# A change to a kernel

A Trainium2 kernel in raw Bass. Each change is traced through the code before it is run; then its result is given, and at the end why.

## The inputs

From the reference program:

~~~python
D_MODEL = 1024
BATCH = 1
SEQ = 512
DEPTH = 2
HEAD_DIM = 64
N_Q_HEADS = 8
N_KV_HEADS = 2
GQA_GROUP = N_Q_HEADS // N_KV_HEADS
WINDOW = 128
ROPE_THETA = 10000.0
RET_HEADS = 4
RET_QK_DIM = 128
RET_V_DIM = 2 * RET_QK_DIM
RET_CHUNK = 128
RET_THETA = 10000.0
D_FF = 4 * D_MODEL
EPS = 1e-6
ATT_Q = N_Q_HEADS * HEAD_DIM
ATT_KV = N_KV_HEADS * HEAD_DIM
RET_QK = RET_HEADS * RET_QK_DIM
RET_V = RET_HEADS * RET_V_DIM
SPLIT_SIZES = (ATT_Q, ATT_KV, ATT_KV, RET_QK, RET_QK, RET_V, RET_V, D_MODEL, D_MODEL)
W_IN = sum(SPLIT_SIZES)
SPLIT_POINTS = tuple(int(v) for v in np.cumsum(SPLIT_SIZES)[:-1])
CHUNK = 64
Q_BLOCK = 128
ATT_HEADS = 8
ATT_HEAD_DIM = 64
IDX_HEADS = 8
IDX_DIM = 64
TOPK_MAX = 256
ROPE_THETA_2 = 500000.0
ROPE_FRACTION_DIV = 4
GLA_HEADS = 4
GLA_DK = 128
GLA_DV = 256
GLA_GATE_RANK = 16
GLA_TAU = 16.0
D_FF_2 = 2816
CONV_WIDTH = 3
LN_EPS = 1e-5
DN_ALPHA = (2.0 * DEPTH) ** 0.25
DN_BETA = (8.0 * DEPTH) ** -0.25
IDXQ_WIDTH = IDX_HEADS * IDX_DIM
def setup_inputs(seed=0):
    out = dict(first_inputs(seed))
    for name, value in second_inputs(seed + 1).items():
        if name != "x":
            out[name + "_2"] = value
    return out
def setup_inputs(seed=0):
    import zlib
    import numpy as np
    out = dict(_drawn_inputs(seed))
    spreads = {}
    factors = {'sinks': 6.766,
     'gla_b_gate_2': 4.4,
     'gla_norm_g_2': 8.0,
     'b_mix_out_2': 2.699,
     'conv_b_2': 6.002}
    for name, (base, spread) in spreads.items():
        noise = np.random.default_rng([zlib.crc32(name.encode()), seed]).standard_normal(out[name].shape)
        drawn = base * np.exp(spread * noise) if base else spread * noise
        out[name] = __import__('jax').numpy.asarray(drawn.astype(out[name].dtype))
    for name, factor in factors.items():
        out[name] = (out[name] * factor).astype(out[name].dtype)
    return out
~~~

## The kernel

This version passes the check below. Parts that the changes do not touch are left out, as marked.

~~~python
from contextlib import ExitStack
import numpy as np
import concourse.bass as bass
from concourse import mybir
F32 = mybir.dt.float32
F32R = mybir.dt.float32r
I32 = mybir.dt.int32
ALU = mybir.AluOpType
ACT = mybir.ActivationFunctionType
AX = mybir.AxisListType.X
P = 128
D = 1024
S = 512
DEPTH = 2
KD = D // P
NB = S // P
# ... lines 17 to 27 left out
GLA_HEADS, GLA_DK, GLA_DV, GLA_RANK, GLA_TAU = 4, 128, 256, 16, 16.0
# ... lines 29 to 41 left out
def _stream(i):
# ... lines 43 to 61 left out
    for l in range(DEPTH):
        w = i["w_in_2"][l]
        aq, ak, av, iq, ik, iw, gq, gk, gv, glr, gr, ga, gb = np.split(
# ... lines 65 to 70 left out
        gvp, grp = _cols(gv), _cols(gr)
        out += [gvp[0]]
        for h in range(GLA_HEADS - 1):
            out += [gvp[h + 1], grp[h]]
        out += [grp[GLA_HEADS - 1]]
# ... lines 76 to 106 left out
CA = dict(ident=0, ones=128, decay=512, xi=1024, zeta=1536, mask=1540)
CB = dict(ident=0, ones=128, later=384, total=512, inv=514)
CW = 1796
# ... lines 110 to 151 left out
    def after(self, *names, own=True):
        need = {}
        for name in names:
            if name is None or (name not in self.marks and not self.marks.get("complete")):
                continue
            who, n = self.marks[name]
            need[who] = max(need.get(who, 0), n)
        if own:
            need[self.name] = self.n
        for who, n in need.items():
            if n > 0:
                self.eng.wait_ge(self.sems[who], n)
    def done(self, instruction, *name):
        instruction.then_inc(self.sem, 1)
        self.n += 1
        if name:
            self.marks[name if len(name) > 1 else name[0]] = (self.name, self.n)
def program(nc, stream, x_in, consts_in, rot_in, vec_in, wgate_in, pos_in, out, marks):
    ctx = ExitStack()
    with ctx:
# ... lines 172 to 189 left out
        CT = sb("ct", [P, CW])
        ROT = sb("rotary", [P, 2, S])
        VEC = sb("vec", [P, 2, VW])
        ST = sb("stats", [P, 108])
        WG = sb("w_gate", [32, S])
        PS = ctx.enter_context(nc.psum_tensor("ps", [P, 8, S], F32))
# ... lines 196 to 221 left out
        def at_b(l):
            n = DEPTH * NPA + NPB * l
            return dict(iq=n, misc=n + 2, q=n + 3, k=n + 5, v=n + 7, ga=n + 9, gq=n + 13, gk=n + 15, wa=n + 16,
                        gv=n + 19, gb=n + 27, wb=n + 31, wo=n + 35, ff=n + 39)
# ... lines 226 to 231 left out
        def _(sp):
# ... lines 233 to 247 left out
        def _(pool):
# ... lines 249 to 279 left out
        def pairs_a(l):
            out = []
            for i in range(16):
                n, j = i // 4, i % 4
                k0, nk = max(n - 1, 0), min(n + 1, 2)
                out.append(dict(nk=nk * P, q=AR[:, j, n * P:(n + 1) * P], k=AR[:, 4, k0 * P:(k0 + nk) * P],
                                v=lambda kb, k0=k0: AR[:, 5, (k0 + kb) * P:(k0 + kb + 1) * P],
                                mask=CT[:, 1796 - nk * P:1796], sink=2 * j,
# ... lines 288 to 290 left out
        def pairs_b(l):
            out = []
            for i in range(16):
                b, j = i // 4, i % 4
                out.append(dict(nk=(b + 1) * P, q=AR[:, j, b * P:(b + 1) * P], k=AR[:, 4 + j, 0:(b + 1) * P],
                                v=lambda kb, j=j: AR[:, 14 + kb, 2 * j * 64:(2 * j + 2) * 64],
                                mask=mask_b(b), sink=None,
                                ready=[("b", l, "roped", 7)] + [("read", "b", l, "av", p, m) for p in range(2) for m in range(2)],
# ... lines 299 to 313 left out
        def run(work, n=1):
            for _ in range(n):
                next(work, None)
# ... lines 317 to 335 left out
        def _(pe):
# ... lines 337 to 350 left out
            def gemm_tiles(n, kt, ms, xh, xl, ready, name, halves=False):
                s = n % 2
                pe.wait_ge(lo_ready, n + 3)
                for m in range(ms):
# ... lines 355 to 365 left out
                    bank_reader[b] = ("read",) + name(m)
# ... lines 367 to 369 left out
            def gemm(*args):
                for _ in gemm_tiles(*args):
                    pass
            def gemm_first(n, kt, ms, xh, xl, ready, name):
# ... lines 374 to 378 left out
                for k in range(kt):
                    T.after(ready(k), own=False)
                    for m in range(ms):
# ... lines 382 to 384 left out
                        if k == kt - 1:
                            T.done(mm, *name(m))
                            bank_reader[banks[m]] = ("read",) + name(m)
                marks[("panel", n)] = marks[name(ms - 1)]
            def gemm_tok(*args):
                for _ in tok_tiles(*args):
                    pass
            def tok_tiles(n, ready, name, halves=False):
                s = n % 2
                pe.wait_ge(lo_ready, n + 3)
                for t in range(NB):
                    if t % 2 == 0:
                        b = next_bank(name(t // 2))
                        T.after(bank_reader[b], own=False)
                    for k in range(KD):
                        if t == 0:
                            T.after(ready(k), own=False)
                        ps = PS[:, b, (t % 2) * 256:(t % 2) * 256 + 256]
                        xh, xl = XH[:, k, t * P:(t + 1) * P], XL[:, k, t * P:(t + 1) * P]
                        wh, wl = WH[:, s, k * 256:(k + 1) * 256], WL[:, s, k * 256:(k + 1) * 256]
                        pe.matmul(ps, xh, wh, start=(k == 0), stop=False)
                        pe.matmul(ps, xl, wh, start=False, stop=False)
                        mm = pe.matmul(ps, xh, wl, start=False, stop=(k == KD - 1))
                    if t % 2:
                        T.done(mm, *name(t // 2))
                        bank_reader[b] = ("read",) + name(t // 2)
                        if t == NB - 1:
                            marks[("panel", n)] = marks[name(1)]
                    if t % 2 or halves:
                        yield
            def tok_pair(n, name, ready, t, l):
                for p in range(2):
                    yield from tok_tiles(n + p, ready, lambda m: (t, l, name, p, m))
            def column_sums(src, kt, bank, ready, after, name):
                T.after(*after, own=False)
                for k in range(kt):
                    T.after(ready(k), own=False)
                    mm = pe.matmul(PS[:, bank, :], CT[:, 128:256], src(k), start=(k == 0), stop=(k == kt - 1))
                    T.done(mm, *name, k)
                marks[name] = marks[name + (kt - 1,)]
            def token_sums(acc, bank, ready, name):
                T.after(ready, bank_reader[bank], own=False)
                for c in range(NB):
                    mm = pe.matmul(PS[:, bank, c:c + 1], acc[:, c * P:(c + 1) * P], CT[:, 128:129], start=True, stop=True)
                T.done(mm, *name)
            def keep_clock(bank, n):
                T.after(bank_reader[bank], own=False)
                for _ in range(2 * n):
                    pe.matmul(PS[:, bank, 0:2 * P], CT[:, 128:256], CT[:, 0:256], start=True, stop=True)
            def spread(bank, ready, name):
                T.after(ready, bank_reader[bank], own=False)
                for c in range(NB):
                    mm = pe.matmul(PS[:, bank, c * P:(c + 1) * P], ST[:, 104 + c:105 + c].broadcast_to([P, P]), CT[:, 0:128],
# ... lines 438 to 446 left out
            def attention(pairs, l, t, fillers):
# ... lines 448 to 455 left out
                def transposes(i):
                    nk = pairs[i]["nk"]
                    T.after((t, l, "p", i), *[(t, l, "pt_read", i - 1)] if i else bank_reader[6:8], own=False)
                    for v in range(2):
                        for c in range(0, nk, P):
                            mm = pe.transpose(PS[:, 6 + v, c:c + P], probs(i, nk)[:, v, c:c + P], CT[:, 0:128])
# ... lines 462 to 473 left out
                run(fillers, pieces(t)[0])
                scores(2)
                for i in range(16):
# ... lines 477 to 479 left out
                    run(fillers, pieces(t)[i + 1])
# ... lines 481 to 483 left out
                for _ in fillers:
                    pass
# ... lines 486 to 492 left out
            def mixer_gemms(l, w, t, gates):
                ring[0] = 4
                for _ in gates:
                    pass
# ... lines 497 to 501 left out
            def ffn(l, t, ff, groups, kt, base_t, base_d, base_h, h_ready, behind_panel=None, behind_tile=None):
# ... lines 503 to 505 left out
                def first_up():
# ... lines 507 to 511 left out
                    for k, j in steps:
                        if j == 0:
                            T.after(h_ready(k), own=False)
# ... lines 515 to 519 left out
                def up(g, s):
                    n = up_panel(ff, g, per)
                    slot = (up_panel(ff, s if isinstance(g, int) else s + 2, per)) % 2
                    for p in range(2):
                        pe.wait_ge(lo_ready, n + p + 3)
                        if isinstance(g, int) and g == 0 and p == 0:
                            if l or t == "b":
                                pe.wait_ge(up_read, base_t)
                            for k in range(KD):
                                T.after(h_ready(k), own=False)
# ... lines 530 to 593 left out
            for l in range(DEPTH):
# ... lines 595 to 598 left out
                h_ready = lambda k: (t, l, "h_lo", k)
                gemm_first(w["q"], KD, 2, XH, XL, h_ready, lambda m: (t, l, "q", m))
                gemm(w["kv"], KD, 2, XH, XL, h_ready, lambda m: (t, l, "q", 4 + m))
                T.after("consts_a", own=False)
                gemm(w["q"] + 2, KD, 2, XH, XL, h_ready, lambda m: (t, l, "q", 2 + m))
                T.after(("read", t, l, "q", 5), bank_reader[6], own=False)
                for n in range(NB):
                    mm = pe.transpose(PS[:, 6, n * P:(n + 1) * P], AR[:, 18, n * P:(n + 1) * P], CT[:, 0:128])
                T.done(mm, t, l, "v_tok")
                def retention_tiles(p, halves=False):
                    return gemm_tiles(w["rq"] + p, KD, 2, XH, XL, h_ready, lambda m: (t, l, "rqk", 2 * p + m), halves)
                for _ in retention_tiles(0):
                    pass
                bank_reader[6] = (t, l, "v_read")
                def fillers():
                    for p in range(1, 4):
                        yield from retention_tiles(p, True)
                    for p in range(4):
                        yield from gemm_tiles(w["ga"] + p, KD, 2, XH, XL, h_ready, lambda m: (t, l, "ga", 2 * p + m), True)
                    yield from tok_tiles(w["rv0"], h_ready, lambda m: (t, l, "rv", 0, m), True)
# ... lines 619 to 624 left out
                def fillers():
                    for h in range(RET_HEADS):
                        yield from gemm_tiles(w["rv"] + 2 * h + 1, KD, 2, XH, XL, h_ready, lambda m: (t, l, "rg", h, m))
                        if h + 1 < RET_HEADS:
                            yield from tok_tiles(w["rv"] + 2 * h + 2, h_ready, lambda m: (t, l, "rv", h + 1, m))
# ... lines 630 to 633 left out
                fill = fillers()
                for h in range(RET_HEADS):
                    q, k, v = AR[:, 6 + h, :], AR[:, 10 + h, :], values_a(h).rearrange("p a (b e) -> p (a b) e", b=2)
                    run(fill)
                    T.after((t, l, "r_out_read", h - 1) if h else (t, l, "s_read", 15), own=False)
                    for c in range(NB):
# ... lines 640 to 642 left out
                    for c in range(NB):
                        mm = pe.transpose(PS[:, 5, c * P:(c + 1) * P], k[:, c * P:(c + 1) * P], CT[:, 0:128])
# ... lines 645 to 647 left out
                    run(fill)
                    T.after((t, l, "kz", h), ("read", t, l, "rv", h, 0), ("read", t, l, "rv", h, 1),
                            (t, l, "state", h - 1, 3) if h else (t, l, "pt_read", 15), own=False)
                    for c in range(NB - 1):
# ... lines 652 to 654 left out
                    run(fill, 2 if h + 1 < RET_HEADS else 1)
                    T.after((t, l, "rs_decayed", h), (t, l, "qx", h), (t, l, "state", h, 3), own=False)
                    for e in range(2):
                        for c in range(NB):
# ... lines 659 to 666 left out
                run(fill)
# ... lines 668 to 680 left out
            for l in range(DEPTH):
                w, t = at_b(l), "b"
                T.after("consts_b", own=False)
                h_ready = lambda k: (t, l, "x_lo", k)
                for i in range(3):
                    (gemm if i else gemm_first)(w["iq"] + i, KD, 2, XH, XL, h_ready, lambda m: (t, l, "q", tiles_b(i)[m]))
                T.after(("read", t, l, "q", 13), bank_reader[6], own=False)
                for n in range(NB):
                    mm = pe.transpose(PS[:, 6, n * P:(n + 1) * P], AR[:, 18, n * P:(n + 1) * P], CT[:, 0:128])
# ... lines 690 to 699 left out
                for i in range(3, 7):
                    work = gemm_tiles(w["iq"] + i, KD, 2, XH, XL, h_ready, lambda m: (t, l, "q", tiles_b(i)[m]))
                    for j in tiles_b(i):
                        run(work)
                        for u in dots_behind(j):
                            dots(u)
                    run(work)
                bank_reader[4] = bank_reader[5] = (t, l, "dots_read", 10)
                bank_reader[6] = bank_reader[7] = (t, l, "dots_read", 11)
                for _ in tok_pair(w["v"], "av", h_ready, t, l):
                    pass
                for p in range(2):
                    gemm(w["ga"] + p, KD, 2, XH, XL, h_ready, lambda m: (t, l, "ga", 2 * p + m))
                def fillers():
                    for p in range(2, 4):
                        yield from gemm_tiles(w["ga"] + p, KD, 2, XH, XL, h_ready, lambda m: (t, l, "ga", 2 * p + m), True)
                    for p in range(2):
                        yield from gemm_tiles(w["gq"] + p, KD, 2, XH, XL, h_ready, lambda m: (t, l, "gq", 2 * p + m), True)
                    yield from tok_tiles(w["gk"], h_ready, lambda m: (t, l, "gk", 0, m), True)
                attention(pairs_b(l), l, t, fillers())
                T.after((t, l, "glr"), ("w_gate", l), own=False)
                for n in range(NB):
                    T.after((t, l, "s_read", 15) if n < 2 else (t, l, "pt_read", 15), own=False)
                    T.done(pe.matmul(PS[:, 4 + n, :], AR[0:32, 13, n * P:(n + 1) * P], WG[:, :],
                                     start=True, stop=True), t, l, "gate", n)
                for p in range(2):
                    (gemm if p else gemm_first)(w["wa"] + p, 4, 4, YH, YL, lambda k: (t, l, "ao_lo", k),
                                                lambda m: (t, l, "wa", 4 * p + m))
                gemm_tok(w["wa"] + 2, h_ready, lambda m: (t, l, "gk", 1, m))
# ... lines 729 to 745 stand in the diff
                    for h in range(GLA_HEADS):
                        if h + 1 < GLA_HEADS:
                            yield from tok_tiles(w["gv"] + 2 * h + 1, h_ready, lambda m: (t, l, "gv", h + 1, m))
                        yield from gemm_tiles(w["gv"] + min(2 * h + 2, 7), KD, 2, XH, XL, h_ready, lambda m: (t, l, "gr", h, m))
                    yield from gates
                def variance(h):
                    column_sums(lambda e: TMP[:, 0, :], 1, 3, lambda e: (t, l, "o_sq_sum", h),
                                [(t, l, "o_ms_read", h - 1) if h else bank_reader[3]], (t, l, "o_ms", h))
# ... lines 754 to 760 stand in the diff
                        if c % 2 == 0:
                            T.after((t, l, "state", h, c - 2) if c else ((t, l, "state", h - 1, 6) if h else bank_reader[2]),
                                    own=False)
                        T.done(pe.matmul(kv_bank(h, c),
                                         AR[hp:hp + 64, 4 + c // 2, h * P:(h + 1) * P],
                                         v[hp:hp + 64, c // 2, :], start=True, stop=True), t, l, "gkv", h, c)
                    kv(0)
                    kv(1)
                    for c in range(8):
                        T.after((t, l, "state", h, c), (t, l, "o_out_read", h - 1) if h and c == 0 else None, own=False)
                        for e in range(2):
                            mm = pe.matmul(PS[:, 6 + e, c * 64:(c + 1) * 64],
                                           AR[:, 12, (c % 2) * 256 + e * P:(c % 2) * 256 + (e + 1) * P],
                                           YSCR[:, KD + 4 + h, c * 64:(c + 1) * 64], start=True, stop=True)
                        T.done(mm, t, l, "g_out", h, c)
                        if c % 2 == 0 and c + 2 < 8:
                            kv(c + 2)
                            kv(c + 3)
                        if c % 2:
                            run(fill)
                        if c == 1 and h:
                            variance(h - 1)
                run(fill, 2)
                variance(GLA_HEADS - 1)
# ... lines 785 to 805 left out
        def _(act):
# ... lines 807 to 826 left out
            def read(name, dst, func=ACT.Copy, *after, **kw):
                A.after(name, *after)
                A.done(act.activation(dst, bank_of(*name), func, **kw), *(("read",) + name))
# ... lines 830 to 840 left out
            def root(sums, n, eps, name, after):
                A.after(*after)
                e = 96 if eps == EPS else 97
                A.done(act.activation(TMP[:, 3, :], sums, ACT.Sqrt, scale=1.0 / n, bias=ST[:, e:e + 1]), *name)
            def attention(pairs, l, t, fillers):
                def exponentials(i):
                    U, c, pr = pairs[i], 8 * (i % 2), probs(i, pairs[i]["nk"])
                    A.after((t, l, "negmax", i))
                    for v in range(2):
                        if v:
                            A.after()
                        A.done(act.activation(pr[:, v, :], pr[:, v, :], ACT.Exp, bias=ST[:, c + 2 + v:c + 3 + v],
                                              scale=-1.0, accum_out=ST[:, c + 4 + v:c + 5 + v]), t, l, "exp", i)
                    if U["sink"] is not None:
                        A.after()
                        A.done(act.activation(ST[:, c + 6:c + 8], ST[:, c + 6:c + 8], ACT.Exp), t, l, "exp", i)
# ... lines 857 to 865 left out
                run(fillers, tiles_in(t, -1))
                for i in range(17):
# ... lines 868 to 873 left out
                    if i < 16:
                        run(fillers, tiles_in(t, i))
# ... lines 876 to 878 left out
                for _ in fillers:
                    pass
            def gate_reads(l, w, t):
                for p in range(4):
                    hi(w["gb"] + p + 1)
                    for m in range(2):
                        j = 2 * p + m
                        free = (t, l, "r_gated", 3, 1) if j >= 6 else (t, l, "r_ms", 3) if j in (2, 3) else (t, l, "r_gated", 2, 1)
                        read((t, l, "gb", j), SB[:, j, :], ACT.Sigmoid, free if t == "a" else None)
                        yield
            def mixer_gemms(l, w, t, gates, squared=iter(())):
                rot = next_rot(l, t)
                if rot is not None:
                    run(gates, 1)
                    if t == "a":
                        const_dma(act, CT[:, 256:CW], consts_in[1, :, 256:CW], "consts_b")
                        run(gates, 2)
                    const_dma(act, AR[:, 12, :].bitcast(I32), pos_in, ("pos", rot))
                for _ in gates:
                    pass
# ... lines 899 to 913 left out
                for p in range(3):
                    hi(w["wo"] + p + 1)
                    if p:
                        run(squared, 2)
                hi_own(t, l, w["ff"])
                run(squared, 2)
# ... lines 920 to 1017 left out
            def warm_root():
                A.after("eps")
                A.done(act.activation(ST[:, 98:99], ST[:, 96:97], ACT.Sqrt))
            def token_root(bank, ready, name):
                A.after(ready)
                A.done(act.activation(ST[:, 100:104], PS[:, bank, 0:NB], ACT.Sqrt, scale=1.0 / D, bias=ST[:, 96:97]), *name)
            def norm(t, l, which, squared, bank, second_panel, to_x=False):
                for _ in squared:
                    pass
                if (t, l, which) == ("a", 0, "n1"):
                    const_dma(act, CT[:, 256:CW], consts_in[0, :, 256:CW], "consts_a")
# ... lines 1029 to 1037 left out
            const_dma(act, CT[:, 0:256], consts_in[0, :, 0:256], "ident_ones")
            const_dma(act, VEC[:, 0, :], vec_in[0], "vec0")
            for l in range(DEPTH):
# ... lines 1041 to 1048 left out
                for m in range(2):
                    read((t, l, "q", m), AR[:, m, :])
                hi(w["kv"] + 1)
                read((t, l, "q", 4), AR[:, 4, :])
                read((t, l, "q", 5), AR[:, 18, :])
                hi(w["q"] + 3)
                for m in range(2, 4):
                    read((t, l, "q", m), AR[:, m, :])
                A.after((t, l, "v_tok"))
                A.done(act.activation(AR[:, 5, :], PS[:, 6, :], ACT.Copy), t, l, "v_read")
                def retention_reads(p):
                    hi(w["rq"] + p + 1)
                    for m in range(2):
                        read((t, l, "rqk", 2 * p + m), AR[:, 6 + 2 * p + m, :])
                        yield
                def filler_reads():
                    for p in range(1, 4):
                        yield from retention_reads(p)
                    for p in range(4):
                        hi(w["ga"] + p + 1)
                        for m in range(2):
                            read((t, l, "ga", 2 * p + m), G[:, 2 * p + m, :], ACT.Sigmoid)
# ... lines 1071 to 1073 left out
                    for m in range(2):
                        read((t, l, "rv", 0, m), values_a(0)[:, m, :])
                        yield
                for _ in retention_reads(0):
                    pass
# ... lines 1079 to 1084 left out
                def rv_reads(h):
                    hi(w["rv"] + 2 * h + 1)
                    for m in range(2):
                        read((t, l, "rv", h, m), values_a(h)[:, m, :], ACT.Copy, (t, l, "ao_lo", 3),
# ... lines 1089 to 1091 left out
                def retention_fill_reads():
                    for h in range(RET_HEADS):
                        hi(w["rv"] + 2 * h + 2)
                        for m in range(2):
                            read((t, l, "rg", h, m), rg_unit(h, m), ACT.Silu,
                                 (t, l, "r_gated", h - 2, m) if h >= 2 else (t, l, "r_out", h - 1, 1) if h else None)
# ... lines 1098 to 1102 left out
                reads = retention_fill_reads()
                for h in range(RET_HEADS + 1):
                    run(reads)
                    if h < RET_HEADS:
                        A.after((t, l, "rkt", h), (t, l, "kv", h - 1) if h else (t, l, "pt", 15))
                        z = CA["zeta"] + h
                        A.done(act.activation(TMP[:, 1, :], PS[:, 5, :], ACT.Copy, scale=CT[:, z:z + 1]), t, l, "kz", h)
                    if h:
                        root(PS[:, 3, :], RET_V, EPS, (t, l, "r_ms_read", h - 1), [(t, l, "r_ms", h - 1), "eps"])
                    run(reads)
                    if h:
                        for e in range(2):
                            i = 2 * (h - 1) + e
                            split_hi(YH[:, i, :], AR[:, 18 + e, :], [(t, l, "r_gated", h - 1, e), (t, l, "wa", 7)],
                                     (t, l, "r_hi", i))
                    if h < RET_HEADS:
                        run(reads, 2 if h + 1 < RET_HEADS else 1)
# ... lines 1120 to 1126 left out
                squared = norm_squares(t, l, "n2", lambda k: ("read", t, l, "wo", k))
                mixer_gemms(l, w, t, gates, squared)
                def stream_hi(k):
                    A.after(("read", t, l, "wo", k), (t, l, "wo", 7))
                    g = VA["g_mlp"] + k
                    A.done(act.activation(XH[:, k, :], X[:, k, :], ACT.Copy, scale=VEC[:, l % 2, g:g + 1]), t, l, "h2_hi", k)
                run(squared)
# ... lines 1134 to 1138 left out
                for _ in squared:
                    pass
# ... lines 1141 to 1150 left out
            for l in range(DEPTH):
# ... lines 1152 to 1158 left out
                for i in range(7):
                    if i:
                        hi(w["iq"] + i + 1)
                    for j in tiles_b(i):
                        read((t, l, "q", j), AR[:, j if j < 13 else 18, :])
# ... lines 1164 to 1166 left out
                def tok_read(name, p, m):
                    u0 = (14 if name == "av" else 4) + 2 * m
                    A.after((t, l, name, p, m))
                    A.done(act.activation(AR[:, u0:u0 + 2, p * 256:(p + 1) * 256],
                                          bank_of(t, l, name, p, m).rearrange("p (a b) -> p a b", a=2), ACT.Copy),
                           "read", t, l, name, p, m)
# ... lines 1173 to 1176 left out
                def gate_a_reads(p):
                    hi(w["ga"] + p + 1)
                    for m in range(2):
                        read((t, l, "ga", 2 * p + m), G[:, 2 * p + m, :], ACT.Sigmoid)
                        yield
                for p in range(2):
                    for _ in gate_a_reads(p):
                        pass
                def filler_reads():
                    for p in range(2, 4):
                        yield from gate_a_reads(p)
                    for p in range(2):
                        hi(w["gq"] + p + 1)
                        for m in range(2):
                            read((t, l, "gq", 2 * p + m), YSCR[:, KD + 4 + 2 * p + m, :])
                            if (p, m) == (1, 1):
                                hi(w["wa"])
                            yield
                    for m in range(2):
                        tok_read("gk", 0, m)
                        yield
                attention(pairs_b(l), l, t, filler_reads())
                hi(w["wa"] + 1)
                for n in range(NB):
                    A.after((t, l, "gate", n))
                    A.done(act.activation(TMP[:, n, :], PS[:, 4 + n, :], ACT.Abs), t, l, "gate_abs", n)
                for n in range(NB):
                    A.after((t, l, "gate_abs", n), own=False)
                    A.done(act.activation(TMP[:, n, :], TMP[:, n, :], ACT.Exp, scale=-1.0), t, l, "gate_exp", n)
                for n in range(NB):
                    A.after((t, l, "gate_exp", n), own=False)
                    A.done(act.activation(TMP[:, n, :], TMP[:, n, :], ACT.Ln, bias=1.0), t, l, "soft", n)
                for p in range(1, 3):
                    hi(w["wa"] + p + 1)
                for m in range(2):
                    tok_read("gk", 1, m)
# ... lines 1213 to 1222 stand in the diff
                    for m in range(2):
                        A.after((t, l, "gv_mean", h, m), (t, l, "g_out", h - 2, 7) if h >= 2 else None)
                        for c in range(2):
                            e, mean = slice(256 * c, 256 * c + 256), 4 * (h % 2) + 2 * m + c
                            A.done(act.activation(AR[:, 14 + 2 * (h % 2) + m, e], bank_of(t, l, "gv", h, m)[:, e],
                                                  ACT.Identity, bias=ST[:, mean:mean + 1]), "read", t, l, "gv", h, m)
                        yield
                gates = gate_reads(l, w, t)
                def filler_reads():
                    for h in range(GLA_HEADS):
                        if h + 1 < GLA_HEADS:
                            yield from gv_reads(h + 1)
# ... lines 1235 to 1241 stand in the diff
                    for e in range(2):
                        A.after((t, l, "o_copied", h, e), (t, l, "kd", 3), (t, l, "o_ms", h - 1) if h else None)
                        A.done(act.activation(TMP[:, e, :], AR[:, 18 + e, :], ACT.Square), t, l, "o_sq", h, e)
                def gla_hi(h):
# ... lines 1246 to 1254 stand in the diff
                    run(reads)
                    if h:
                        root(PS[:, 3, :], GLA_DV, LN_EPS, (t, l, "o_ms_read", h - 1), [(t, l, "o_ms", h - 1), "eps"])
                    run(reads)
                    run(reads)
                    if h:
                        gla_hi(h - 1)
                    if h < GLA_HEADS:
                        for e in range(2):
                            A.after((t, l, "g_out", h, 7), (t, l, "r_lo", 2 * h - 1) if h else None)
                            A.done(act.activation(AR[:, 18 + e, :], PS[:, 6 + e, :], ACT.Copy, scale=GLA_DK ** -0.5),
                                   t, l, "o_copied", h, e)
                        marks[(t, l, "o_out_read", h)] = ("act", A.n)
                        run(reads)
                mixer_gemms(l, w, t, gates)
                for which, gain in (("ln1", VB["ln1_g"]), ("ln2", VB["ln2_g"])):
                    warm_root()
                    for _ in squares(lambda k: X[:, k, :], KD, lambda k: YSCR[:, k, :], lambda k: (t, l, which + "_centered", k),
                            lambda k: None, (t, l, which + "_sq")):
                        pass
                    A.after((t, l, which + "_token_ms"), "eps")
                    A.done(act.activation(ST[:, 100:104], ST[:, 100:104], ACT.Sqrt, scale=1.0 / D, bias=ST[:, 97:98]),
# ... lines 1277 to 1298 left out
        def _(dve):
            V = Steps(dve, "dve", sems["dve"], marks, sems)
            dve.sem_inc(down_added, CREDIT)
            V.done(dve.memset(ST[:, 96:97], EPS))
            V.done(dve.memset(ST[:, 97:98], LN_EPS), "eps")
# ... lines 1304 to 1306 left out
            def rope(x, swap, name, after, part=TMP[:, 2, :]):
                V.after(*after)
                V.done(dve.stream_shuffle(part, x, swap))
                V.after()
                V.done(dve.tensor_tensor(part, part, ROT[:, 1, :], ALU.mult))
# ... lines 1312 to 1314 left out
                V.done(dve.tensor_tensor(x, x, part, ALU.add), *name)
# ... lines 1316 to 1328 left out
            def token_inverse(t, l, which):
                V.after((t, l, which + "_root"))
                V.done(dve.reciprocal(ST[:, 104:108], ST[:, 100:104]), t, l, which + "_inverse")
# ... lines 1332 to 1350 left out
            def attention(pairs, l, t, steps):
                def maxima(i):
# ... lines 1353 to 1355 left out
                    for v in range(2):
                        least = ST[:, 16 + U["sink"] + v:17 + U["sink"] + v] if U["sink"] is not None else -TAKEN
                        V.done(dve.tensor_tensor_reduce(pr[:, v, :], U["mask"], PS[:, 4 + v, 0:nk], -(HD ** -0.5), least,
                                                        ALU.add, ALU.min, ST[:, c + 2 + v:c + 3 + v]), t, l, "s_read", i)
                    marks[(t, l, "negmax", i)] = ("dve", V.n)
                    if U["sink"] is not None:
                        V.after()
                        V.done(dve.tensor_tensor(ST[:, c + 6:c + 8], ST[:, c + 2:c + 4],
                                                 ST[:, 16 + U["sink"]:18 + U["sink"]], ALU.subtract), t, l, "negmax", i)
                def normalise(i):
# ... lines 1366 to 1368 left out
                    if U["sink"] is not None:
                        V.done(dve.tensor_tensor(ST[:, c + 4:c + 6], ST[:, c + 4:c + 6], ST[:, c + 6:c + 8], ALU.add))
                        V.after()
                    V.done(dve.reciprocal(ST[:, c:c + 2], ST[:, c + 4:c + 6]))
                    V.after()
                    V.done(dve.tensor_tensor(pr, pr, ST[:, c:c + 2].unsqueeze(2).broadcast_to([P, 2, nk]), ALU.mult),
# ... lines 1375 to 1377 left out
                for i in range(16):
                    run(steps, rounds(i) if t == "b" else min(i, 1))
# ... lines 1380 to 1385 left out
            def branch_gate(l, t):
                for m in range(8):
                    V.after((t, l, "wa", m), ("read", t, l, "ga", m))
                    V.done(dve.tensor_tensor(G[:, m, :], G[:, m, :], bank_of(t, l, "wa", m), ALU.mult),
                           "read", t, l, "wa", m)
            def angles(l):
# ... lines 1392 to 1395 left out
                V.done(dve.tensor_scalar(angle, angle, CT[:, 514:515], None, ALU.mult))
# ... lines 1397 to 1400 left out
                for part in (6.28125, 2 * np.pi - 6.28125):
                    V.after()
                    V.done(dve.scalar_tensor_tensor(angle, turns, -part, angle, ALU.mult, ALU.add))
                V.after()
                V.done(dve.tensor_scalar(angle, angle, -3.1415925, 3.1415925, ALU.max, ALU.min), "b", l, "angle")
            def rot_tables(l):
                V.after(("b", l, "sines"))
                V.done(dve.tensor_scalar(ROT[:, 1, :], ROT[:, 1, :], CT[:, 515:516], None, ALU.mult))
# ... lines 1409 to 1412 left out
            def mixer_gemms(l, t):
# ... lines 1414 to 1416 left out
                for m in range(8):
                    V.after((t, l, "wb", m), ("read", t, l, "gb", m))
                    V.done(dve.tensor_tensor(SB[:, m, :], SB[:, m, :], bank_of(t, l, "wb", m), ALU.mult),
                           "read", t, l, "wb", m)
# ... lines 1421 to 1427 left out
                for m in range(8):
                    V.after((t, l, "wo", m), (t, l, "x_scaled", m) if t == "b" else None)
                    V.done(dve.tensor_tensor(X[:, m, :], X[:, m, :], bank_of(t, l, "wo", m), ALU.add), "read", t, l, "wo", m)
                    if m >= 2 and (t == "b" or m < 7):
                        run(adding)
# ... lines 1433 to 1438 left out
                for _ in adding:
                    pass
            def ffn(l, t, groups, kt, base_t, base_d, base_h, adding):
# ... lines 1442 to 1489 left out
                def down(gc, gi, i):
                    g = gc + gi * i
                    for m in range(8):
# ... lines 1493 to 1495 left out
                        if gi == 0 and gc == groups - 1 and m >= 2:
                            if t == "b":
                                dve.wait_ge(down_added, CREDIT + base_d + 8 * g + m)
                            run(adding)
# ... lines 1500 to 1511 left out
                for _ in adding:
                    pass
            for l in range(DEPTH):
# ... lines 1515 to 1517 left out
                if l == 0:
                    run(square_sums(t, l, "n1"), KD)
# ... lines 1520 to 1523 left out
                V.done(dve.tensor_scalar(ST[:, 16:24], VEC[:, l % 2, o:o + 8], -1.0, None, ALU.mult))
                for j in (0, 1, 4, 2, 3):
                    rope(AR[:, j, :], SWAP_A, (t, l, "roped", j), [("read", t, l, "q", j), ("rot", l, 0)])
                def retention_ropes():
                    for j in range(8):
                        rope(AR[:, 6 + j, :], SWAP_R, (t, l, "roped", 5 + j), [("read", t, l, "rqk", j), ("rot", l, 1)],
# ... lines 1530 to 1533 left out
                def per_chunk(c0):
                    return CT[:, c0:c0 + P].unsqueeze(1).broadcast_to([P, NB, P])
                def chunks(ap):
                    return ap.rearrange("p (c i) -> p c i", c=NB)
                for h in range(RET_HEADS + 1):
# ... lines 1539 to 1541 left out
                    if h < RET_HEADS:
                        dec, xi = CA["decay"] + h * P, CA["xi"] + h * P
# ... lines 1544 to 1549 left out
                    if h:
                        inverse_root([(t, l, "r_ms_read", h - 1)])
                        for e in range(2):
                            V.after((t, l, "r_copied", h - 1, e))
                            V.done(dve.tensor_tensor(AR[:, 18 + e, :], AR[:, 18 + e, :], TMP[:, 3, :], ALU.mult))
                            V.after(("read", t, l, "rg", h - 1, e))
                            V.done(dve.tensor_tensor(AR[:, 18 + e, :], AR[:, 18 + e, :], rg_unit(h - 1, e), ALU.mult),
                                   t, l, "r_gated", h - 1, e)
# ... lines 1558 to 1575 left out
            for l in range(DEPTH):
                t = "b"
                V.after("vec2" if l == 0 else "vec3")
                def rope_b(j):
                    rope(AR[:, j, :], SWAP_B, (t, l, "roped", j), [("read", t, l, "q", j), (t, l, "rot_tables")],
# ... lines 1581 to 1583 left out
                iw = ST[:, 32:64].rearrange("p (n h) -> p n h", n=NB)
                V.after((t, l, "iw"))
                V.done(dve.tensor_scalar(iw, PS[:, 6, :].rearrange("p (n c) -> p n c", n=NB)[:, :, 32:40], 8 ** -0.5, None,
# ... lines 1587 to 1596 left out
                def weigh(i):
                    b = 1 + i // 4
                    sc = mask_b(b)
                    for u in (2 * i, 2 * i + 1):
# ... lines 1601 to 1603 left out
                        wcol = ST[:, 32 + 8 * b + h:33 + 8 * b + h]
# ... lines 1605 to 1615 left out
                def top_k():
                    for b in range(1, NB):
                        sc, other, best = mask_b(b), AR[:, 12, 0:(b + 1) * P], ST[:, 24:32]
                        for r in range(TOPK // 8):
                            src, dst = (sc, other) if r % 2 == 0 else (other, sc)
                            V.after((t, l, "dots", 11))
                            V.done(dve.max(best, src))
                            V.after()
                            V.done(dve.match_replace(dst, best, src, TAKEN))
                            if r == TOPK // 8 - 1:
                                V.after()
                                V.done(dve.tensor_scalar(sc, sc, TAKEN, NEG, ALU.not_equal, ALU.mult), t, l, "mask", b)
                            yield
                selection = top_k()
                run(selection, 2 * (TOPK // 8))
                attention(pairs_b(l), l, t, selection)
                for n in range(NB):
                    V.after((t, l, "soft", n), (t, l, "ao_hi", 3))
                    V.done(dve.scalar_tensor_tensor(AR[:, 8 + n, :], PS[:, 4 + n, :], 0.0, TMP[:, n, :],
                                                    ALU.min, ALU.subtract), t, l, "la", n)
                branch_gate(l, t)
                for n in range(NB):
                    V.after((t, l, "decay_read", n), *[("read", t, l, "gk", p, n // 2) for p in range(2)])
                    V.done(dve.tensor_tensor(AR[:, 4 + n, :], AR[:, 4 + n, :], TMP[:, n, :], ALU.mult), t, l, "kd", n)
# ... lines 1640 to 1646 stand in the diff
                    else:
                        V.done(dve.scalar_tensor_tensor(new, old, ST[:, 64 + 8 * h + c:65 + 8 * h + c], ps,
                                                        ALU.mult, ALU.add), t, l, "state", h, c)
                def value_mean(h, m):
                    mean = ST[:, 4 * (h % 2) + 2 * m:4 * (h % 2) + 2 * m + 2]
                    V.after((t, l, "gv", h, m), ("read", t, l, "gv", h - 2, m) if h >= 2 else None)
                    V.done(dve.tensor_reduce(mean, bank_of(t, l, "gv", h, m).rearrange("p (c e) -> p c e", c=2), AX, ALU.add))
                    V.after()
                    V.done(dve.tensor_scalar(mean, mean, -1.0 / GLA_DV, None, ALU.mult), t, l, "gv_mean", h, m)
                def gate(h):
                    for e in range(2):
                        g = VB["gla_g"] + 2 * h + e
                        V.after((t, l, "o_sq", h, e))
                        V.done(dve.scalar_tensor_tensor(AR[:, 18 + e, :], AR[:, 18 + e, :], VEC[:, l % 2, g:g + 1],
                                                        TMP[:, 3, :], ALU.mult, ALU.mult))
                        V.after(("read", t, l, "gr", h, e))
                        V.done(dve.tensor_tensor(AR[:, 18 + e, :], AR[:, 18 + e, :], AR[:, 8 + 2 * (h % 2) + e, :], ALU.mult),
# ... lines 1664 to 1669 stand in the diff
                            state(h, c)
                    if h:
                        V.after((t, l, "o_sq", h - 1, 0), (t, l, "o_sq", h - 1, 1))
                        V.done(dve.tensor_tensor(TMP[:, 0, :], TMP[:, 0, :], TMP[:, 1, :], ALU.add), t, l, "o_sq_sum", h - 1)
                    for c in range(2, 4):
# ... lines 1675 to 1688 stand in the diff
                        state(h, 6)
                        state(h, 7)
                    if h:
# ... lines 1692 to 1697 stand in the diff
                        ffn(l, t, FF2_GROUPS, 2, *bases(t, l), x_sums(t, l, "ln2"))
                    for k in range(KD):
                        V.after((t, l, which + "_mean"), own=False)
                        V.done(dve.scalar_tensor_tensor(X[:, k, :], PS[:, 4, :], -1.0 / D, X[:, k, :], ALU.mult, ALU.add),
                               t, l, which + "_centered", k)
                    for c in range(NB):
                        V.after((t, l, which + "_ms"), own=False)
                        V.done(dve.tensor_tensor_reduce(TMP[:, 3, c * P:(c + 1) * P], CT[:, 0:128],
                                                        PS[:, 5, c * P:(c + 1) * P], 1.0, 0.0, ALU.mult, ALU.add,
                                                        ST[:, 100 + c:101 + c]), t, l, which + "_token_ms")
                    token_inverse(t, l, which)
                    for k in range(KD + 1):
                        if k < KD:
                            V.after((t, l, which + "_sq", k), (t, l, which + "_spread"), own=False)
                            g = (VB["ln1_g"] if which == "ln1" else VB["ln2_g"]) + k
                            V.done(dve.scalar_tensor_tensor(X[:, k, :], X[:, k, :], VEC[:, l % 2, g:g + 1], PS[:, 7, :],
                                                            ALU.mult, ALU.mult), t, l, which + "_scaled", k)
                        j = k - 1
                        if k and (which == "ln1" or l + 1 < DEPTH):
                            b = (VB["ln1_b"] if which == "ln1" else VB["ln2_b"]) + j
                            V.after((t, l, which + "_hi", j), own=False)
# ... lines 1719 to 1722 left out
def kernel(**inputs):
# ... lines 1724 to 1736 left out
    def build(marks):
        nc = bacc.Bacc("TRN2", target_bir_lowering=False, num_devices=1)
        args = [nc.dram_tensor(n, a.shape, mybir.dt.from_np(a.dtype), kind="ExternalInput").ap() for n, a in arrays.items()]
        args.append(nc.dram_tensor("y_t", (D, S), F32, kind="ExternalOutput").ap())
# ... lines 1741 to 1748 left out
~~~

## The check

Each version is built for the chip and then run in the instruction-level simulator with its race detector on. The run must end, and the outputs must be finite and agree with the reference within bounds. A version can fail by a data race, a semaphore race, a deadlock, NaN or inf, wrong values, a read of memory that it has not written, or a refusal by the build. The simulator fills memory that was never written with NaN and refuses most reads of bytes that still belong to an earlier tile.

## Change 1, to the kernel above

~~~diff
--- before.py
+++ after.py
@@ -729,17 +729,25 @@
                 def decay(n):
                     T.done(pe.matmul(PS[:, decay_bank(n), :], CT[:, 384:512], AR[:, 8 + n, :], start=True, stop=True),
                            t, l, "decay", n)
+                def totals(part):
+                    for h in range(2 * part, 2 * part + 2):
+                        for n in range(NB):
+                            mm = pe.matmul(PS[:, 6, h * 8 + 2 * n:h * 8 + 2 * n + 2], AR[:, 8 + n, h * P:(h + 1) * P],
+                                           CT[:, 512:514], start=True, stop=True)
+                    T.done(mm, t, l, "totals", part)
                 T.after((t, l, "la", 3), own=False)
-                for n in range(NB - 1):
+                for n in range(2):
                     decay(n)
-                for h in range(GLA_HEADS):
-                    for n in range(NB):
-                        mm = pe.matmul(PS[:, 6, h * 8 + 2 * n:h * 8 + 2 * n + 2], AR[:, 8 + n, h * P:(h + 1) * P],
-                                       CT[:, 512:514], start=True, stop=True)
-                T.done(mm, t, l, "totals")
+                totals(0)
+                decay(2)
                 T.after((t, l, "decay_read", 0), own=False)
                 decay(3)
-                gemm_tok(w["gv"], h_ready, lambda m: (t, l, "gv", 0, m))
+                first_values = tok_tiles(w["gv"], h_ready, lambda m: (t, l, "gv", 0, m))
+                run(first_values)
+                T.after((t, l, "totals_read", 0), own=False)
+                totals(1)
+                for _ in first_values:
+                    pass
                 ring[0] = 2
                 gates = gate_tiles(l, w, t)
                 def fillers():
@@ -754,7 +762,9 @@
                 fill = fillers()
                 for h in range(GLA_HEADS):
                     v = AR[:, 14 + 2 * (h % 2):16 + 2 * (h % 2), :].rearrange("p a (b e) -> p (a b) e", b=2)
-                    T.after(("read", t, l, "gv", h, 0), ("read", t, l, "gv", h, 1), (t, l, "totals_read"),
+                    if h == 0:
+                        run(fill)
+                    T.after(("read", t, l, "gv", h, 0), ("read", t, l, "gv", h, 1), (t, l, "totals_read", 1),
                             (t, l, "kd", 3), own=False)
                     def kv(c):
                         hp = 64 * (c % 2)
@@ -1213,10 +1223,14 @@
                 def decay_read(n):
                     A.after((t, l, "decay", n), (t, l, "la", 3))
                     A.done(act.activation(TMP[:, n, :], PS[:, decay_bank(n), :], ACT.Exp), t, l, "decay_read", n)
-                for n in range(NB - 1):
-                    decay_read(n)
-                A.after((t, l, "totals"))
-                A.done(act.activation(ST[:, 64:96], PS[:, 6, 0:32], ACT.Exp), t, l, "totals_read")
+                def totals_read(part):
+                    c = 16 * part
+                    A.after((t, l, "totals", part))
+                    A.done(act.activation(ST[:, 64 + c:80 + c], PS[:, 6, c:c + 16], ACT.Exp), t, l, "totals_read", part)
+                decay_read(0)
+                decay_read(1)
+                totals_read(0)
+                decay_read(2)
                 decay_read(3)
                 def gv_reads(h):
                     hi(w["gv"] + max(2 * h, 1))
@@ -1235,7 +1249,7 @@
                         hi(w["gv"] + min(2 * h + 3, 8))
                         for m in range(2):
                             read((t, l, "gr", h, m), AR[:, 8 + 2 * (h % 2) + m, :], ACT.Silu,
-                                 (t, l, "r_gated", h - 2, m) if h >= 2 else (t, l, "totals"))
+                                 (t, l, "r_gated", h - 2, m) if h >= 2 else (t, l, "totals", 1))
                             yield
                     yield from gates
                 def gla_squares(h):
@@ -1246,9 +1260,13 @@
                     for e in range(2):
                         split_hi(YH[:, 2 * h + e, :], AR[:, 18 + e, :], [(t, l, "r_gated", h, e), (t, l, "wa", 7)],
                                  (t, l, "r_hi", 2 * h + e))
-                for _ in gv_reads(0):
+                values = gv_reads(0)
+                run(values)
+                totals_read(1)
+                for _ in values:
                     pass
                 reads = filler_reads()
+                run(reads)
                 for h in range(GLA_HEADS + 1):
                     if h:
                         gla_squares(h - 1)
@@ -1640,7 +1658,7 @@
                 def state(h, c):
                     ps = kv_bank(h, c)
                     new, old = AR[:, 12, (c % 2) * 256:(c % 2) * 256 + 256], AR[:, 12, ((c + 1) % 2) * 256:((c + 1) % 2) * 256 + 256]
-                    V.after((t, l, "gkv", h, c | 1), (t, l, "totals_read"),
+                    V.after((t, l, "gkv", h, c | 1), (t, l, "totals_read", 1),
                             (t, l, "g_out", h, c - 2) if c >= 2 else ((t, l, "g_out", h - 1, c + 6) if h else None))
                     if c == 0:
                         V.done(dve.tensor_copy(new, ps), t, l, "state", h, c)
@@ -1664,6 +1682,7 @@
                                t, l, "r_gated", h, e)
                 value_mean(0, 0)
                 value_mean(0, 1)
+                value_mean(1, 0)
                 for h in range(GLA_HEADS + 1):
                     for c in range(2):
                         if h < GLA_HEADS:
@@ -1675,14 +1694,12 @@
                         if h < GLA_HEADS:
                             state(h, c)
                     if h + 1 < GLA_HEADS:
-                        value_mean(h + 1, 0)
+                        value_mean(h + 1, 1)
                     if h:
                         inverse_root([(t, l, "o_ms_read", h - 1)])
                     if h < GLA_HEADS:
                         state(h, 4)
                         state(h, 5)
-                    if h + 1 < GLA_HEADS:
-                        value_mean(h + 1, 1)
                     if h:
                         gate(h - 1)
                     if h < GLA_HEADS:
@@ -1692,6 +1709,8 @@
                         for e in range(2):
                             i = 2 * (h - 1) + e
                             lo(YL[:, i, :], AR[:, 18 + e, :], YH[:, i, :], [(t, l, "r_hi", i)], (t, l, "r_lo", i))
+                    if h + 2 < GLA_HEADS:
+                        value_mean(h + 2, 0)
                 mixer_gemms(l, t)
                 for which in ("ln1", "ln2"):
                     if which == "ln2":
~~~

### Trace

1. The hunks in order.
- PE, after `la`: `totals` splits into parts 0 and 1 (16 columns each of bank 6). The order becomes decay 0, decay 1, totals(0), decay 2, decay 3, half of the `gv` 0 panel, totals(1), the other half.
- PE, GLA head loop: one extra `run(fill)` before head 0; the wait becomes `("totals_read", 1)`.
- ACT: `totals_read(part)` writes `ST[:, 64+c:80+c]` from `PS[:, 6, c:c+16]`; part 0 sits between decay reads 1 and 2.
- ACT: the `gr` read waits for `("totals", 1)`.
- ACT: `totals_read(1)` goes between the two `gv` 0 reads; an extra `run(reads)` precedes the loop.
- DVE: `state` waits for `totals_read` 1; `value_mean(h, 0)` moves one phase earlier and `value_mean(h, 1)` moves before `state(h, 4)`.

2. Totals columns. Old columns were `h*8+2n` to `+2`, for h 0..3, so 0..31. Part 0 has h = 0, 1 (columns 0..15) and part 1 has h = 2, 3 (16..31). ACT reads `c:c+16` with c = 0 and 16 and writes ST 64..79 and 80..95. DVE reads `64 + 8*h + c`, at most 95. Every column is written under a matching part.

3. Do the `start=True` matmuls of part 1 damage part 0 in bank 6? The Trainium skill's PSUM page says the first matmul of a group clears the written bits over the bank, not the data, and each of these is a single-matmul group on its own columns. Part 0 has also been read by then: `T.after((t, l, "totals_read", 0), own=False)` stands before `totals(1)`. That line also keeps PE's writes off bank 6 during ACT's first read. ACT's second read waits for `("totals", 1)`, and PE's next bank 6 write, `g_out` of head 0, lies behind `(t, l, "totals_read", 1)`.

4. Could decay 2, now issued beside `totals_read(0)`, hit bank 6? `decay_bank` is left out. In the old order totals followed decay 2 with no wait for `decay_read` 2, so a shared bank 6 would have been an unordered write against a read in passing code. Decay 3 still waits for `decay_read` 0, and `decay_read` 0 no longer has anything new in front of it. The banks stay apart.

5. Does the half `gv` 0 panel suspend safely? `tok_tiles` without `halves` yields at t = 1, after `T.done(mm, *name(0))`, when the accumulations of that bank are closed. Then totals(1), then t = 2, 3 in another bank. ACT reads `gv` 0,0 after `gv_mean` 0,0, which DVE makes after its four `kd` steps, which need only decay reads 0..3. ACT issues those before `gv_reads(0)`. Then ACT waits for `totals` 1, for which PE needs only `totals_read` 0. No cycle.

6. `la` is in AR units 8..11, and `gr` 0 and 1 overwrite those units. Their wait is now `("totals", 1)`, the last PE instruction to read them; decays 0..3 stand ahead of it on PE, and the Trainium skill's TensorE page has matmuls complete in program order. Had the wait stayed on part 0, `gr` could have overtaken part 1; it did not stay.

7. First trips with the extra fill. PE fill order is `gv` 1,0; 1,1; `gr` 0,0; 0,1; `gv` 2,0 and so on, two ring banks. PE makes `gv` 1,0 before `kv(0)`; DVE's `value_mean(1, 0)` stands before `state(0, 0)`, so it is served. Its panel `gv+1` needs `hi(gv+1)`, which ACT issues at the start of `gv_reads(0)`. ACT's extra `run(reads)` issues `hi(gv+2)`, whose old panel `gv` is finished, and reads 1,0 into AR 16 after `gv_mean` 1,0. The old reader of AR 16, attention, is behind that same PE mark.
 At c = 1 PE makes 1,1; DVE takes its mean after `state(0, 3)`, when PE has long passed that point. At c = 3 `gr` 0,0 needs the read of 1,0, done. At c = 5 `gr` 0,1 needs the read of 1,1, which follows that mean. At c = 7 `gv` 2,0 needs the read of `gr` 0,0 and `hi(gv+3)`, both before ACT's wait for `g_out` 0,7.

8. Does `value_mean(2, 0)` at the end of DVE's head 0 block? It waits for `gv` 2,0, issued by PE right after `g_out` 0,7, and the needed `state(0, 7)` is earlier on DVE. It overwrites ST 0..1 behind `("read", t, l, "gv", 0, 0)`. ACT then reads 2,0 into AR 14 after `g_out` 0,7, so the head 0 operands are consumed.

9. Middle trip, head 1. ACT runs squares(0), reads `gv` 2,1, then does root(0). DVE does states 0 and 1, `o_sq_sum` 0, states 2 and 3, `value_mean(2, 1)`, then waits for `o_ms_read` 0. PE at c = 1 emits `gv` 2,1 and then `variance(0)`, so ACT's read and root are fed. PE at c = 7 makes `gv` 3,0 from panel `gv+5`, whose `hi` is issued with `gr` 1 after root(0). ACT's overwriting copy to AR 18/19 waits for `r_lo`, and DVE's `lo` precedes the moved `value_mean(3, 0)`. Open.

10. That last "open" closes: `value_mean(3, 0)` waits for `gv` 3,0 and the read of `gv` 1,0, neither of which depends on later DVE work. ST 4..5 are free by that read.

11. Last trips. At head 2, c = 7, PE makes `gr` 3,0; ACT reads it to AR 10 after `r_gated` 1,0, already made by `gate(1)`. Head 3 makes `gr` 3,1 and gates 0, 1, 2; the final `run(fill, 2)` makes gates 3 and 4, if `gate_tiles`, left out, yields per tile. Gate 4 uses panel `gb+2`; `hi(gb+2)` comes with ACT's gate 2 read at the end of head 3. Its bank needs gate 2's read, same place. So `variance(3)` is reached, and root(3) follows ACT's gate 3 read. ACT's gates 4 and 5 precede `gla_hi(3)`; PE emits gate 5 at the head of `mixer_gemms`, which waits for no `r_hi` first in the printed lines.

12. Names: every printed use of `totals` and `totals_read` carries a part. Left-out lines might hold another use; none is visible. New operands are ACT from PSUM to SBUF in fp32 and PE from SBUF, legal forms.

13. Weighing: the riskiest new access is totals(1) into bank 6 after ACT's partial read, closed by the wait on `("totals_read", 0)`; the riskiest order is DVE's early means, closed by the matching extra PE and ACT steps. No fault is met, so the forecast is a pass, with the unseen bank and gate lines as the remaining doubt.

Verdict before the run: it passes the check (chance of passing: 87 in 100).

### Result

The version passed the check. It also gave the right result on a Trainium2 chip.

## Why change 1 passed

A near version deadlocked:

~~~text
DeadlockException: Deadlock detected!
simulate(): machine quiescent with 42 timeline(s) still parked — deadlock:
  core 0 I-17634: parked on SemWait { wait: SyncWait { sync_type: semaphore, id: 115, ant_name: Some("dve_done"), wait_mode: sem_ge_imm, wait_value: Some(901), wait_reg: None }, receive_overhead_ns: 4 }
  core 0 I-206: parked on SemWait { wait: SyncWait { sync_type: semaphore, id: 102, ant_name: Some("hi_ready"), wait_mode: sem_ge_reg, wait_value: None, wait_reg: Some("Pool_tmp_203") }, receive_overhead_ns: 35 }
[cut]
~~~

From that version to this one:

~~~diff
--- before.py
+++ after.py
@@ -1694,4 +1694,6 @@
                         if h < GLA_HEADS:
                             state(h, c)
+                    if h + 1 < GLA_HEADS:
+                        value_mean(h + 1, 1)
                     if h:
                         inverse_root([(t, l, "o_ms_read", h - 1)])
@@ -1699,6 +1701,4 @@
                         state(h, 4)
                         state(h, 5)
-                    if h + 1 < GLA_HEADS:
-                        value_mean(h + 1, 1)
                     if h:
                         gate(h - 1)
~~~

The tight place is head 1, after the extra `run(reads)` put ACT's value reads one step ahead. ACT now issues `gla_squares(0)`, the read of `gv` 2,1, and only then `root(...)`, which makes `o_ms_read` 0. That read waits for `gv_mean` 2,1 from DVE's `value_mean(2, 1)`. DVE's `inverse_root([(t, l, "o_ms_read", h - 1)])` waits for ACT's root. So DVE must issue `value_mean(h + 1, 1)` before `inverse_root`, and this version does, straight after `state(h, 3)`. PE feeds both: at `c == 1` of head 1 it emits `gv` 2,1 and then `variance(0)`.

The near version left `value_mean(h + 1, 1)` after `state(h, 5)`. In head 1 ACT then waits for DVE's mean while DVE waits for ACT's root, on any schedule. The message shows a wait on `dve_done` for 901. That this is ACT's read is likely, since it names no engine or pair. Its `hi_ready` wait is likely a consequence.

The kernel before the change had the late mean safely: without the extra step ACT's read before `root` was `gv` 2,0, whose mean stood before `inverse_root`.

The rule comes from the code: each engine's stream is in order, so a wait must not stand ahead of the work that satisfies it.

The trace in hindsight. Step 9 decided it: it lists ACT's read of `gv` 2,1 before root(0), and DVE's `value_mean(2, 1)` before the wait for `o_ms_read` 0, the order the near version lacked. It did not say that the reverse closes a cycle.

Step 5 is false in "which need only decay reads 0..3": the `kd` steps also wait for `("read", t, l, "gk", p, n // 2)` for p 0 and 1, which ACT issues earlier.

Step 7 is false in "when PE has long passed that point": `state(0, 3)` needs `gkv` 3 and `g_out` 0,1, both issued before `gv` 1,1. The wait inside `value_mean` covers it.

Step 6 is false in "`gr` could have overtaken part 1": ACT issues `totals_read(1)`, which waits for `("totals", 1)`, before any `gr` read, and PE issues totals(1) before the `gr` tiles, so the order holds without that wait. Step 1 slips an index: it is `value_mean(h + 1, 1)` that moves before `state(h, 4)`.

Steps 4, 5, 7 and 11 rested partly on left-out bank and gate code; the pass and the chip result bear those parts out here.

To carry over. When a change moves one engine's reads a step ahead, list for each head what that engine now issues before the result another engine waits for, and check that the other engine issues those reads' inputs before that wait.
